# A change to a kernel

A Trainium2 kernel in Tile. Each change is traced through the code before it is run; then its result is given, and at the end why.

## The inputs

From the reference program:

~~~python
D_MODEL = 1024
BATCH = 1
SEQ = 512
DEPTH = 1
GRID_W = 64
D_MIX = D_MODEL
EPS = 1e-6
CONV_W = 256
CONV_K = 3
NA_HEADS = 4
NA_DH = 64
NA_W = NA_HEADS * NA_DH
NA_KH = 8
NA_KW = 16
GDN_HEADS = 4
GDN_DK = 128
GDN_DV = 128
GDN_W = GDN_HEADS * GDN_DV
GDN_CONV_K = 3
GDN_CHUNK = 64
GDN_QKV = 2 * GDN_HEADS * GDN_DK + GDN_W
IN_SPLITS = (CONV_W, CONV_W, CONV_W, NA_W, NA_W, NA_W, GDN_QKV, GDN_W, 2 * GDN_HEADS, 2 * GDN_HEADS)
D_IN = 3 * CONV_W + 3 * NA_W + GDN_QKV + GDN_W + 4 * GDN_HEADS
N_GROUPS = 4
EXPERTS_PER_GROUP = 8
N_EXPERTS = N_GROUPS * EXPERTS_PER_GROUP
TOP_K = 2
D_EXPERT = 512
MOE_BLOCK = 256
CHUNK = 64
HEAD_DIM = 64
N_HEADS_FOX = 8
N_HEADS_CHUNK = 8
WIDTH_FOX = N_HEADS_FOX * HEAD_DIM
WIDTH_CHUNK = N_HEADS_CHUNK * HEAD_DIM
LEFT_CHUNKS = 8
BAND_CHUNKS = LEFT_CHUNKS + 1
REL_CLIP = 128
Q_BLOCK = 128
D_FF = 2816
CONV_WIDTH = 3
LN_EPS = 1e-5
N_MOD = 6
PROJ_COLS = sum(PROJ_SIZES)
_drawn_inputs = setup_inputs
def setup_inputs(seed=0):
    out = dict(first_inputs(seed))
    for name, value in second_inputs(seed + 1).items():
        if name != "x":
            out[name + "_2"] = value
    return out
def setup_inputs(seed=0):
    import zlib
    import numpy as np
    out = dict(_drawn_inputs(seed))
    spreads = {}
    factors = {'norm_mix_w': 4.857,
     'norm_ffn_w': 15.078,
     'na_rpb': 50.373,
     'gdn_a_log': 2.99,
     'gdn_norm_w': 41.841,
     'router_group_b': 64.0,
     'router_expert_b': 64.0,
     'rel_bias_2': 5.837,
     'conv_b_2': 8.0,
     'b_ada_2': 6.537,
     'ln1_b_2': 5.416,
     'ln2_b_2': 5.681}
    for name, (base, spread) in spreads.items():
        noise = np.random.default_rng([zlib.crc32(name.encode()), seed]).standard_normal(out[name].shape)
        drawn = base * np.exp(spread * noise) if base else spread * noise
        out[name] = __import__('jax').numpy.asarray(drawn.astype(out[name].dtype))
    for name, factor in factors.items():
        out[name] = (out[name] * factor).astype(out[name].dtype)
    return out
~~~

## The kernel

This version passes the check below. Parts that the changes do not touch are left out, as marked.

~~~python
import math
from contextlib import ExitStack, contextmanager
import concourse.bass as bass
import concourse.tile as tile
from concourse import bass_utils, mybir
from concourse._compat import with_exitstack
F32 = mybir.dt.float32
F32R = mybir.dt.float32r
BF16 = mybir.dt.bfloat16
I32 = mybir.dt.int32
AF = mybir.ActivationFunctionType
OP = mybir.AluOpType
AX = mybir.AxisListType
P = 128
T = 512
D = 1024
KT = D // P
NTT = T // P
NEG = -1.0e30
CAP = 64
NE = 32
NS, NS2, NS3 = 3, 5, 2
XLAG = 2
NPRE = 4
NOV = 2
# ... lines 26 to 42 stand in the diff
WB = 4
LEAD = 12.0
LA = 4
AE = (0, 0, 1, 1)
QB, PTB, NCB = 12, 4, 4
NR = T // CAP - 1
# ... lines 49 to 58 left out
def order_tiles(spec):
    c, out = {}, []
    for ch in spec:
        i = c[ch] = c.get(ch, -1) + 1
        out.append(("g", "kqv".index(ch), i) if ch in "kqv" else ("c", i // 3, i % 3) if ch == "c" else (ch, i, 0))
    return out
TILES = order_tiles(ORD)
_COLS = {}
# ... lines 67 to 73 stand in the diff
_ROWS = {}
_n = 0
for _name, _w in (("dtb", 8), ("alog", 8), ("rbias", 36), ("bf", 8), ("iota", 32), ("e512", 32)):
    _ROWS[_name] = (_n, _n + _w)
    _n += _w
NROW = _n
_CM = {n: i for i, n in enumerate(("LT", "GT", "LE", "GE", "L16", "L32", "L64"))}
NCM = len(_CM)
class Plan:
    def __init__(self):
        self.st, self.now, self.at = [], 0.0, {}
    def add(self, prio, gen, after=0.0):
        self.st.append([prio, len(self.st), self.now + after, gen, ()])
        self.st.sort(key=lambda s: s[:2])
    def done(self, name, after=0.0):
        self.at[name] = self.now + after
    def run(self):
        while self.st:
            best, soon = None, 1e9
            for s in self.st:
                if any(n not in self.at for n in s[4]):
                    continue
                r = max([s[2]] + [self.at[n] for n in s[4]])
                if r <= self.now:
                    best = s
                    break
                soon = min(soon, r)
            if best is None:
                assert soon < 1e9, [(s[0], s[4]) for s in self.st]
                self.now = soon
                continue
            c = next(best[3], None)
            if c is None:
                self.st.remove(best)
            elif isinstance(c[0], str):
                best[4], best[2] = c, self.now
            else:
                self.now += c[0]
                best[2], best[4] = self.now + c[1], ()
def run_all(*gens):
    for g in gens:
        for _ in g:
            pass
@with_exitstack
def kernel_body(ctx: ExitStack, tc: tile.TileContext, a: dict, out, dbg=None, stop=99):
    nc = tc.nc
    PSUM = bass.MemoryType.PSUM
    def open_pool(name, stack=None, **kw):
        s = ExitStack() if stack is None else stack
        return s, s.enter_context(tc.tile_pool(name=name, bufs=1, reuse_waits="tile", **kw))
    const = ctx.enter_context(tc.tile_pool(name="const", bufs=1))
    stream = ctx.enter_context(tc.tile_pool(name="stream", bufs=NS))
    ps = ctx.enter_context(tc.tile_pool(name="ps", bufs=8, space=PSUM))
    small = ctx.enter_context(tc.tile_pool(name="small", bufs=3))
    dpool = ctx.enter_context(tc.tile_pool(name="rows_dram", bufs=1, space=bass.MemoryType.DRAM))
    uid = [0]
    def nm(s):
        uid[0] += 1
        return f"{s}_{uid[0]}"
    def bank():
        return ps.tile([P, 512], F32, tag="b", name=nm("b"))
    def wtile(src, pool=None, tag="ws"):
        kw = {"xs": {"bufs": 2}, "kg": {"bufs": 1}, "we": {"bufs": NE4}}.get(tag, {})
        t = (pool or stream).tile([P, 2048], F32, tag=tag, name=nm(tag), **kw)
        n = 1
        for x in src.shape[1:]:
            n *= x
        v = t[:, :n]
        if len(src.shape) == 4:
            v = v.rearrange("p (a b c) -> p a b c", a=src.shape[1], b=src.shape[2])
        elif len(src.shape) == 3:
            v = v.rearrange("p (a b) -> p a b", a=src.shape[1])
        nc.sync.dma_start(v, src)
        return v
    def mm(o, l, r, start, stop):
        nc.tensor.matmul(o, l, r, start=start, stop=stop)
    def stt(o, i0, s, i1, op0, op1, **kw):
        return nc.vector.scalar_tensor_tensor(o, i0, s, i1, op0=op0, op1=op1, **kw)
    def tt(o, i0, i1, op, eng=None):
        (eng or nc.vector).tensor_tensor(o, i0, i1, op)
    def ts_(o, i0, s1, s2, op0, op1=None, eng=None):
        if op1 is None:
            (eng or nc.vector).tensor_scalar(o, i0, s1, None, op0=op0)
        else:
            (eng or nc.vector).tensor_scalar(o, i0, s1, s2, op0=op0, op1=op1)
    def f32v(x):
        return x.bitcast(F32)
    ENG = (mybir.EngineType.PE, mybir.EngineType.DVE, mybir.EngineType.Activation)
# ... lines 162 to 165 left out
    def in_order(chain=True, ENG=ENG):
        traced = nc.cur_bb.bb.instructions
        last = traced[-1]
        yield
        n = next(k for k in reversed(range(len(traced))) if traced[k] is last) + 1
        prev = {}
        for i in reversed(traced[:n]):
            if i.engine in ENG and i.engine not in prev:
                prev[i.engine] = i
                if len(prev) == len(ENG):
                    break
        for i in traced[n:]:
            if i.engine in ENG:
                if i.engine in prev:
                    order(i, prev[i.engine])
                if chain:
                    prev[i.engine] = i
# ... lines 183 to 188 left out
    ident = const.tile([P, P], F32, name="ident")
    ones = const.tile([P, P], F32, name="ones")
# ... lines 191 to 195 left out
    def col(n, i=None, w=1):
        s, e = _COLS[n]
        return cols[:, s:e] if i is None else cols[:, s + i:s + i + w]
# ... lines 199 to 206 left out
    def row_dram(colv, n, pool, scale=1.0):
        tp = bank()
        nc.tensor.transpose(tp[0:n, 0:colv.shape[0]], colv, ident)
        t = pool.tile([n, P], F32, name=nm("rt"))
# ... lines 211 to 247 left out
    def square(pool, t):
        s_ = pool.tile([P, T], F32, tag="sq", name=nm("sq"), bufs=3)
# ... lines 250 to 260 left out
        for _ in range(3):
# ... lines 262 to 264 left out
    def split(hi, lo, src, leng=None):
        nc.scalar.copy(hi, src)
        tt(lo, src, f32v(hi), OP.subtract, leng)
    class Act:
        def __init__(self, pool, n, tag, bufs):
            self.hi, self.lo = [], []
            for _ in range(n):
                self.hi.append(pool.tile([P, T], F32R, tag=tag, name=nm(tag), bufs=bufs))
                self.lo.append(pool.tile([P, T], F32R, tag=tag, name=nm(tag), bufs=bufs))
    def wsplit(pool, src, shape, bufs, leng=None):
# ... lines 275 to 302 left out
        nc.scalar.activation(t1, t1, AF.Exp, scale=-1.0)
# ... lines 304 to 314 left out
    def c2(name, shape=(P, T), dt=F32):
        return CN.tile(list(shape), dt, tag="t2", name=nm(name), bufs=8)
    def c4(name, shape, dt=F32R):
        return c4p[1].tile(list(shape), dt, tag="w4", name=nm(name), bufs=2 * NW)
    def csplit(src, shape, leng=None):
# ... lines 320 to 325 left out
        nc.scalar.activation(t, x, AF.Tanh, scale=0.5)
# ... lines 327 to 336 left out
    def ada(pool, wname, mod, b, w=None):
        w = wtile(a[wname][b]) if w is None else w
        for j in range(2):
            sc = pool.tile([P, D], BF16, tag="adascr", name=nm("adascr"))
# ... lines 341 to 362 left out
        def tile(shape, dt, tag=None, name=None, bufs=None):
            return ht(tag or name, dt)
# ... lines 365 to 375 left out
    def begin_front():
# ... lines 377 to 413 left out
        rs = small.tile([P, NTT], F32, tag="rs", name=nm("rs"), bufs=2)
# ... lines 415 to 475 left out
            ada_next.append((wn_, md, b, wtile(a[wn_][b]) if wn_ != "c2" else None))
# ... lines 477 to 479 left out
        for _ in range(n):
# ... lines 481 to 496 left out
    def nat_out():
# ... lines 498 to 506 left out
        for jp in range(2):
            nv = ht("nv").rearrange("p (j f) -> p j f", j=2)
            for i in range(2):
                src = nvd[:, 16 * (2 * jp + i):16 * (2 * jp + i) + 16, :].rearrange("r c f -> c r f")
# ... lines 511 to 537 left out
        nc.scalar.activation(o, src, AF.Copy, scale=taps[1])
# ... lines 539 to 547 left out
    def post_nqk(i, o):
        t = na["qk"[i % 2]][i // 2] = c2("nqk")
        nc.scalar.activation(t.rearrange("p (c r) -> p r c", r=8), o.rearrange("p (r c) -> p r c", r=8), AF.Copy,
                             scale=(1.0 if i % 2 else 0.125))
# ... lines 552 to 558 left out
    def post_kqv2(kind, h, cv):
# ... lines 560 to 574 left out
        sc = 1.0 if kind == 0 else float(P)
# ... lines 576 to 599 left out
    def na_units():
# ... lines 601 to 603 left out
        def finish(x):
# ... lines 605 to 613 left out
            for t in range(t0, t1 + 1):
                d_, s_ = PT[t][:, (i - first[t]) * P:(i - first[t] + 1) * P], tp[:, (t - t0) * P:(t - t0 + 1) * P]
# ... lines 616 to 637 left out
        for h in range(4):
# ... lines 639 to 641 left out
            PT = [ht("PT") for _ in range(4)]
# ... lines 643 to 681 left out
    def prep(h):
        C = hs[h]
# ... lines 684 to 718 left out
        X = F1.tile([64, 16, 16], F32, tag="Xb", name=nm("Xb"), bufs=1)
# ... lines 720 to 728 left out
        XT = F1.tile([64, 16, 16], F32, tag="XbT", name=nm("XbT"), bufs=1)
# ... lines 730 to 745 left out
    def levels(h):
        C = hs[h]
        for n in ("L16", "L32", "L64"):
            bt = []
            for d in range(2):
# ... lines 751 to 753 left out
                BT = ht4("BT")
# ... lines 755 to 757 left out
            for d in range(2):
                X, XT, BT = C["X"][d], C["XT"][d], bt[d]
# ... lines 760 to 770 left out
                    nc.tensor.transpose(o[:, c * P:(c + 1) * P], C["X"][d][:, c], ident)
# ... lines 772 to 776 left out
    def scan(h):
        C = hs[h]
        Y = C["Y"]
        yield from need("v%d" % h)
        oN = ht4("oN")
        S = [None, None]
# ... lines 783 to 816 left out
                    Sn = F1.tile([P, P], F32, tag="S%d" % d, name=nm("S"), bufs=2)
# ... lines 818 to 854 left out
    def chain(*gs):
        for g_ in gs:
            yield from g_
# ... lines 858 to 918 left out
    def na_all():
        yield from need("m%d" % ORD.rindex("n"))
        yield 0.0, 2.0
        for _ in na_units():
            yield 1.5, L_NA
    with in_order(False, (mybir.EngineType.SP,)):
# ... lines 925 to 928 left out
        plan.run()
# ... lines 930 to 935 left out
    moe = ExitStack()
    stream2 = moe.enter_context(tc.tile_pool(name="stream2", bufs=NS2, reuse_waits="tile"))
    moe, M = open_pool("moe", moe)
# ... lines 939 to 942 left out
    class C2:
        @staticmethod
        def tile(shape, dt, tag=None, name=None, bufs=None):
            return c2(tag or name, shape, dt)
# ... lines 947 to 964 stand in the diff
    m0, M0 = open_pool("moe0")
    wr = M0.tile([P, KT, 64], F32, name="wr")
    nc.sync.dma_start(wr, a["w_r"])
    msk = M0.tile([P, P], F32, name="msk")
    nc.sync.dma_start(msk, a["cmat"][:, 1, :])
    codes = M0.tile([P, NR + 2, NE], F32, name="codes")
    nc.sync.dma_start(codes.rearrange("p r e -> p (r e)"), a["codes"].broadcast_to([P, (NR + 2) * NE]))
    xt = [M.tile([P, 4, T], F32, tag="xs", name=nm("xt"), bufs=2) for _ in range(2)]
# ... lines 973 to 975 left out
    xb = big.rearrange("p a b -> p (a b)").rearrange("p (j f) -> p j f", j=NTT)
    xsum = RunSum(C2, KT)
# ... lines 978 to 983 left out
    def x1_turn(m):
        tp = bank()
        for j in range(NTT):
            nc.tensor.transpose(tp[:, j * P:(j + 1) * P], xt[m][:, j * P:(j + 1) * P], ident)
        for jp in range(2):
            src = tp[:, jp * 256:jp * 256 + 256].rearrange("p (j f) -> p j f", j=2)
            d_ = xb[:, 2 * jp:2 * jp + 2, m * P:(m + 1) * P]
            if jp or m >= KT - XLAG:
# ... lines 992 to 997 stand in the diff
                w = st["wo"] if m == 0 else wtile(a["w_outT"][m // 2])
            wh, wl = wo_ahead.pop(0) if wo_ahead else csplit(w[:, m % 2], [P, KT, P])
            o = proj_T(wh, wl, yA, KT, KO)
            stt(xt[m], o, mods[:, 16 + m:17 + m], xt[m], OP.mult, OP.add)
            xsum.add(square(C2, xt[m]))
        if m == 0:
            with in_order(False):
                sel = M0.tile([P, 36], F32, name="sel")
                tt(sel, ident[:, 0:36], ident[:, 64:100], OP.add)
                stt(ab[:, 8:16], mods[:, 32:40], 1.0, col("nffn"), OP.add, OP.mult)
                pc = bank()
                for k in NT8:
                    mm(pc[:, 0:36], mods[:, 24 + k:25 + k].to_broadcast([P, P]), wr[:, k, 0:36], k == 0, k == KT - 1)
                lg0 = M0.tile([P, 36], F32, name="lg0")
                tt(lg0, pc[:, 0:36], row("rbias"), OP.add)
                tt(wr, wr, ab[:, 8:16][:, :, None].to_broadcast([P, KT, 64]), OP.mult)
                nc.sync.dma_start(G2, row_dram(mods[:, 40:48], 8, C2).broadcast_to([P, D]))
        if m >= XLAG:
# ... lines 1016 to 1021 stand in the diff
        for m in range(KT - XLAG, KT):
            x1_turn(m)
        dump("x1n", xb)
        m0.close()
        moe.close()
        ya.close()
# ... lines 1028 to 1033 stand in the diff
    for j in range(NTT):
        mm(pt[:, j * 36:(j + 1) * 36], pls[:, j * P:(j + 1) * P], sel, True, True)
    lg = M0.tile([P, NTT, 36], F32, name="lg")
    tt(lg, pt[:, :144].rearrange("p (j e) -> p j e", j=NTT), rs[:, :, None].to_broadcast([P, NTT, 36]), OP.mult)
# ... lines 1038 to 1043 stand in the diff
    def bcl(x, w):
        return x.to_broadcast([P, NTT, w])
    def first_max(vals, w, mx, oh):
        nc.vector.tensor_reduce(mx[:, :, 0], vals, axis=AX.X, op=OP.max)
        t = s3("fm", w)
        idx = s3("ix")
        io = row("iota")[:, None, :w].to_broadcast([P, NTT, w])
        tt(t, vals, bcl(mx, w), OP.is_lt)
        stt(t, t, 1000.0, io, OP.mult, OP.add)
        nc.vector.tensor_reduce(idx[:, :, 0], t, axis=AX.X, op=OP.min)
        tt(oh, io, bcl(idx, w), OP.is_equal)
# ... lines 1055 to 1059 left out
    ts_(pen, og, 1.0, -NEG, OP.subtract, OP.mult)
    tt(el.rearrange("p j (q e) -> p (j q) e", q=4), lg[:, :, 4:36].rearrange("p j (q e) -> p j q e", q=4),
       pen.rearrange("p j q -> p (j q)")[:, :, None].to_broadcast([P, NTT * 4, 8]), OP.add)
# ... lines 1063 to 1067 left out
    Ab = M0.tile([P, NTT, 32], BF16, name="Ab")
    tt(Ab, A1, A2, OP.add)
    ltb = M0.tile([P, P], BF16, name="ltb")
    nc.vector.tensor_copy(ltb, msk)
    onb = M0.tile([P, P], BF16, name="onb")
    nc.vector.tensor_copy(onb, ones)
# ... lines 1074 to 1080 left out
    key = s3("key", 32)
    tt(key, pr_[:, :128].rearrange("p (j e) -> p j e", j=NTT),
       row("e512")[:, None, :].to_broadcast([P, NTT, 32]), OP.add)
    for i, A in enumerate((A1, A2)):
        t = s3("kt", 32)
# ... lines 1086 to 1152 stand in the diff
        nc.gpsimd.indirect_dma_start(out=yd[:, :], out_offset=bass.IndirectOffsetOnAxis(ap=ri[:np_, h:h + 1], axis=0),
                                     in_=Y[:np_], in_offset=None, bounds_check=2 * T - 1, oob_is_err=False)
    seq, nis = list(WSEQ), [0]
# ... lines 1156 to 1163 stand in the diff
        if c != "x":
            seq.append(c)
        pool, tag = {"s": (stream, "ws"), "t": (stream2, "ws2"), "u": (st3[0], "ws3"), "x": (M, "xs"), "k": (M, "kg"),
                     "e": (EX, "we")}[c]
        return wtile(src, pool, tag)
    def wexp(src):
        return ahead.pop(0) if ahead else issue(src)
# ... lines 1171 to 1175 left out
    def order_w(us_):
        for i, u in enumerate(us_):
            for q in range(2):
                yield from wreq(u, q)
            if i:
                yield from wreq(us_[i - 1], 2)
        yield from wreq(us_[-1], 2)
    def static(e):
        return lambda: [[a[n][e, q] for q in range(2)] for n in ("ew1", "ew3", "ew2")]
# ... lines 1185 to 1193 stand in the diff
        nc.vector.tensor_reduce(pg[:, :, 0], eg4, axis=AX.X, op=OP.add)
        nc.vector.reciprocal(pg, pg)
        gt = M.tile([P, 2, NTT], F32, name="gt")
        ex = s3("ex")
        tt(ex, m2, m1, OP.subtract)
# ... lines 1199 to 1202 left out
        tt(gt[:, 0, :], pg[:, :, 0], dn[:, :, 0], OP.mult)
        tt(gt[:, 1, :], gt[:, 0, :], ex[:, :, 0], OP.mult)
        dump("K", K)
        dump("gt", gt)
    def expert(xs, sl, u, wexp=wexp):
        n = sl.stop - sl.start
        r = [slice(0, n), slice(P - n, P)]
        b = [bank(), bank()]
        for kh in range(2):
            w1, w3 = [wexp(x) for x in wreq(u, kh)]
            for i in range(4):
                k = 4 * kh + i
                mm(b[0][r[0], :], xs[:, k, sl], w1[:, i, :], k == 0, k == KT - 1)
                mm(b[1][r[1], :], xs[:, k, sl], w3[:, i, :], k == 0, k == KT - 1)
            if kh == 0:
                yield
        s_, g_ = c2("sil", (n, 512)), c2("ge", (n, 512))
        nc.scalar.activation(s_, b[0][r[0], :], AF.Silu)
        tt(g_, s_, b[1][r[1], :], OP.mult)
        yield
        tp = bank()
        for k in range(4):
            nc.tensor.transpose(tp[:, k * n:(k + 1) * n], g_[:, k * P:(k + 1) * P], ident[0:n, 0:n])
        gT = c2("gT", (P, 4 * n)).rearrange("p (k s) -> p k s", k=4)
        nc.scalar.copy(gT.rearrange("p k s -> p (k s)"), tp[:, :4 * n])
        yield
        b = [bank(), bank()]
        w2s = wreq(u, 2)
        for kh in range(2):
            w2 = wexp(w2s[kh])
            for i in range(2):
                k = 2 * kh + i
                for q in range(2):
                    mm(b[q][r[q], :], gT[:, k, :], w2[:, i, q * 512:(q + 1) * 512], k == 0, k == 3)
        yield [b[q][r[q], :] for q in range(2)]
# ... lines 1238 to 1248 stand in the diff
            tt(Y[r, f_], b[q], G2[r, f_], OP.mult)
    def evac_y(b, Yh, Yl, gsl, r, leng):
        for q in range(2):
            y, f_ = c2("y")[r], slice(q * 512, (q + 1) * 512)
            stt(y, b[q], gsl[r], G2[r, f_], OP.mult, OP.mult)
            split(Yh[r, f_], Yl[r, f_], y, leng)
    def scatter(Yh, Yl, S, js=range(NTT)):
        for j in js:
            for q in range(2):
                f_ = slice(q * 512, (q + 1) * 512)
                b = bank()
                mm(b, S[:, j * P:(j + 1) * P], Yh[:, f_], True, False)
                mm(b, S[:, j * P:(j + 1) * P], Yl[:, f_], False, True)
                tt(xb[:, j, f_], xb[:, j, f_], b, OP.add)
# ... lines 1263 to 1265 left out
                            max_val=NE - 1, engines=(mybir.EngineType.SP,))
        return [[a[n][bass.ds(ev, 1), q].rearrange("o p a b -> (o p) a b") for q in range(2)]
                for n in ("ew1", "ew3", "ew2")]
    late = []
    def results(u, b):
# ... lines 1271 to 1279 stand in the diff
        if "Y" not in ps_:
            ps_["Y"] = out_tile()
        evac(b, ps_["Y"], r)
        if r.stop == P:
            send(ps_["Y"], made[ps_["grp"]][2]["ri"], ps_["h"])
# ... lines 1285 to 1293 stand in the diff
            h(0)
            x = expert(u["xs"](), u["sl"], u)
            next(x)
            h(1)
            if prev:
                next(prev[1])
            h(2)
            next(x)
            h(3)
            if prev:
                results(prev[0], next(prev[1]))
                if "after" in prev[0]:
                    prev[0]["after"]()
            prev = u, x
        end(prev)
    def listing():
        with tc.issue_after(last[0].ins):
            cntf = M0.tile([P, NE], F32, name="cntf")
            nc.vector.tensor_copy(cntf, pr_[:, 128:160])
            ones_r = M0.tile([P, NR * NE], F32, name="ones_r")
            nc.vector.memset(ones_r, 1.0)
            where = M0.tile([P, NR + 2, NE], F32, name="where")
            fl = M0.tile([P, NR, NE], F32, name="fl")
            for r in range(NR):
                ts_(fl[:, r, :], cntf, float(CAP * (r + 1)), None, OP.is_gt)
            two, one, nt, no = [M0.tile([P, NE], F32, name="l%d" % i) for i in range(4)]
# ... lines 1320 to 1326 left out
            ts_(nt, nt, -2.0, float(NSG + 2 * NOV + 1), OP.mult, OP.add)
            tt(nt, nt, two, OP.mult)
            ex1 = M0.tile([P, NE], F32, name="ex1")
            ts_(ex1, no, -float(NSG + 1), 0.0, OP.add, OP.max)
# ... lines 1331 to 1333 left out
            ts_(ex1, where[:, 0, :], float(NSG), None, OP.is_gt)
            stt(where[:, 1, :], where[:, 0, :], 1.0, ex1, OP.add, OP.mult)
            tt(fl[:, 0, :], fl[:, 0, :], two, OP.subtract)
            flf = fl.rearrange("p r e -> p (r e)")
            run = M0.tile([P, NR * NE], F32, name="run")
            nc.vector.tensor_tensor_scan(run, ones_r, flf, 0.0, OP.mult, OP.add)
            stt(where[:, 2:, :].rearrange("p r e -> p (r e)"), run, float(NB), flf, OP.add, OP.mult)
            entc = M0.tile([P, 1], F32, name="entc")
            wf_ = where.rearrange("p r e -> p (r e)")
            stt(wf_, wf_, col("pos1"), codes.rearrange("p r e -> p (r e)"), OP.is_equal, OP.mult, accum_out=entc)
            nc.vector.tensor_copy(olist, bc_rows(entc, 1)[:, :P])
            oef = M0.tile([P, P], F32, name="oef")
# ... lines 1346 to 1380 stand in the diff
                evac(next(x), Y, slice(0, CAP))
                send(Y, ix["ri"], 0, CAP)
    groups = [[{"w": static(e), "n": CAP} for e in range(NPRE)]]
    for p0 in seq_g:
        g_ = []
        for p in range(p0, min(p0 + 4, NB)):
            if p < NSG:
                g_.append({"w": lambda p=p: dyn(p), "n": CAP})
# ... lines 1389 to 1411 stand in the diff
        at = 0
        pairs = [{"grp": n, "h": h} for h in range(2)]
        for i, u in enumerate(g_):
            u["xs"] = lambda n=n: made[n][0]
# ... lines 1416 to 1429 stand in the diff
            t = EX.tile([P, 2048], F32, tag="we", name=nm("yb"), bufs=NE4).rearrange("p (i f) -> p i f", i=2)
            nc.gpsimd.dma_start(t, yd.rearrange("(i j p) f -> j p i f", i=2, j=NTT)[j])
            ts.append(t)
        yield
        for j in range(NTT):
            for i in range(2):
# ... lines 1436 to 1463 stand in the diff
        nc.sync.dma_start(t, a[n].broadcast_to([P, D]))
        return t
    def mrow(pool, c, n):
        t = pool.tile([P, D], F32, name=nm(n))
        for i in range(2):
            nc.scalar.copy(t[:, i * 512:(i + 1) * 512], bc_rows(c[:, 4 * i:4 * i + 4]))
        return t
    def sc1(n, bufs=4):
        return small.tile([P, 1], F32, tag=n, name=nm(n), bufs=bufs)
# ... lines 1473 to 1475 left out
    def turned(act, us, A, B, pool, j0=0, share=9):
        n = len(us) * P
        w_ = slice(j0 * P, j0 * P + n)
        for k in NT8:
            tp = bank()[:, :n]
            for j, u in enumerate(us):
                nc.tensor.transpose(tp[:, j * P:(j + 1) * P], u[:, k * P:(k + 1) * P], ident)
            t = pool.tile([P, n], F32, tag="ntmp", name=nm("ntmp"), bufs=3)
            nc.scalar.activation(act.hi[k][:, w_], tp, AF.Identity, scale=A[:, k:k + 1], bias=B[:, k:k + 1])
            ts_(t, tp, A[:, k:k + 1], B[:, k:k + 1], OP.mult, OP.add)
            tt(act.lo[k][:, w_], t, f32v(act.hi[k][:, w_]), OP.subtract, None if k % share == share - 1 else nc.gpsimd)
# ... lines 1487 to 1489 left out
    if stop <= 4:
        run_all(scatter(*late.pop()))
        dump("x2n", xb)
# ... lines 1493 to 1520 left out
    def scaled(j):
        nmu, v, _ = sums[j]
# ... lines 1523 to 1528 left out
    NG = 8
    wcnt, w2ahead = [0], {}
    def w2_split(i):
        if i % 2 == 0:
            st["w2"] = wtile(a["w_in2T"][i // 2])
        wcnt[0] += 1
        return wsplit(B2, st["w2"][:, i % 2], (KT, P), WB, nc.gpsimd if wcnt[0] % 3 == 0 else None)
    def tile_T(i):
        wh, wl = w2ahead.pop(i, None) or w2_split(i)
        return proj_T(wh, wl, hB, KT)
    v1w = []
    v1p = [[bank() for _ in range(2)] for _ in range(2)]
    def v1_split(hf, w, leng):
        for kp in range(4):
            wh = YA.tile([P, 2, 256], F32R, tag="yA", name=nm("v1"), bufs=16)
            wl = YA.tile([P, 2, 256], F32R, tag="yA", name=nm("v1"), bufs=16)
            split(wh, wl, w[:, 2 * kp:2 * kp + 2], leng)
            v1w.append((wh, wl))
            yield
    def v1_mm(js):
        for hf in range(2):
            for k in NT8:
                wh, wl = [x[:, k % 2] for x in v1w[4 * hf + k // 2]]
                for j in js:
                    t = slice(j * P, (j + 1) * P)
                    for n, (x_, w_) in enumerate(((hB.hi, wh), (hB.lo, wh), (hB.hi, wl))):
                        nc.tensor.matmul(v1p[hf][j // 2][:, j % 2 * 256:j % 2 * 256 + 256], x_[k][:, t], w_,
                                         start=k == 0 and n == 0 and j % 2 == 0, stop=k == KT - 1 and n == 2,
                                         skip_group_check=True)
                if k % 2:
# ... lines 1559 to 1566 stand in the diff
        dram = b2.enter_context(tc.tile_pool(name="dram", bufs=1, space=bass.MemoryType.DRAM))
        x2d = dram.tile([P, NTT, D], F32, name="x2d")
        lf = B2.tile([P, NTT, 8], F32, name="lf")
        cum = B2.tile([P, NTT, 8], F32, name="cum")
        bx, BX = open_pool("BX")
        tr_ = {}
        def get(c):
            if c not in tr_:
                if c in "ABD":
                    tr_[c] = v1_mm({"A": [0], "B": [1], "D": [2, 3]}[c])
# ... lines 1577 to 1580 left out
        for c in SEQ1.split():
            if len(c) == 2:
                {"S": lambda t: run_all(scatter(*last2, [t])), "B": begin, "M": moments, "R": root, "C": scaled}[c[0]](int(c[1]))
            elif c == "s":
                next(s_, None)
# ... lines 1586 to 1588 left out
            else:
                next(get(c), None)
        assert all(next(g_, 0) == 0 for g_ in tr_.values())
    nc.scalar.activation(rx, rx, AF.Sqrt)
# ... lines 1593 to 1606 left out
    def proj_v(br):
# ... lines 1608 to 1614 left out
        for hf in range(2):
            wv = wtile(a["w_v2"][br, hf])
# ... lines 1617 to 1688 left out
    def attention():
# ... lines 1690 to 1716 left out
        for br in (1, 0):
            q = qkv[br]
            for hp in range(4):
                nb, PT = [], []
                for hh in range(2):
                    h = 2 * hp + hh
                    n_ = BA.tile([P, T], F32, tag="ncb", name=nm("ncb"), bufs=NCB)
                    if br == 0:
                        r_ = q["cum"].rearrange("o (j h p) -> o h j p", j=NTT, p=P)[:, h]
# ... lines 1726 to 1729 left out
                    PT.append(BA.tile([P, 1280], F32, tag="PT", name=nm("PT"), bufs=PTB))
# ... lines 1731 to 1763 left out
        for i, _ in enumerate(main):
# ... lines 1765 to 1817 left out
    def mm_tok(o, act, k, j, wh, wl, first, last_):
        s_ = slice(j * P, (j + 1) * P)
# ... lines 1820 to 1823 left out
        t = pool.tile([P, 512], F32, tag="gt", name=nm("gt"), bufs=2)
# ... lines 1825 to 1875 left out
    def up_half(w, o, pair):
        s_ = slice(256 * pair, 256 * pair + 256)
# ... lines 1878 to 1939 left out
    def gf_tile():
        ngf[0] += 1
        if ngf[0] % (16 + NG) < 16:
            return B2.tile([P, T], F32R, tag="hB", name=nm("gf"), bufs=16)
        return B2.tile([P, T], F32R, tag="gate", name=nm("gf"), bufs=NG)
# ... lines 1945 to 1998 left out
    with in_order():
        for j in range(NTT):
            for i, wh, wl in ws:
                mm_tok(o[j], gf, i, j, wh, wl, False, i == NH - 1)
            y = xb[:, j, halves[1]]
            stt(y, o[j], 1.0, y, OP.mult, OP.add, accum_out=s2[:, j, 1:2])
            nmu, v = spread(B6, xb[:, j], [s2[:, j, i:i + 1] for i in range(2)])
            t = B6.tile([P, D], F32, tag="un", name=nm("un"), bufs=2)
            stt(t, xb[:, j], nmu, lng, OP.add, OP.mult)
            root_(v)
            nc.vector.reciprocal(v, v)
            for h_ in halves:
                stt(xb[:, j, h_], t[:, h_], v, lnb[:, h_], OP.mult, OP.add)
                nc.sync.dma_start(out[j][:, h_], xb[:, j, h_])
    b2.close()
def layout(i):
    import numpy as np
    f = np.float32
    A = lambda n: np.asarray(i[n])
    def ftile(w):
        k, n = w.shape
        return w.reshape(k // P, P, n // P, P).transpose(2, 1, 0, 3)
    def slab(t, n=2):
        m = t.shape[0]
        return t.reshape(m // n, n, *t.shape[1:]).transpose(0, 2, 1, 3, 4)
    def fcol(v):
        return v.reshape(-1, P).T
    r = {}
    r["xT"] = A("x")[0].T.reshape(KT, P, T).transpose(1, 0, 2)
    keyc = (np.arange(P) // 64 * 512 + np.arange(P) % 64)[:, None]
    cv = {"c": fcol(A("c")[0]), "c2": fcol(A("c_2")[0]), "nmix": fcol(A("norm_mix_w")[0]),
          "nffn": fcol(A("norm_ffn_w")[0]), "bada": fcol(A("b_ada")[0]), "bada2": fcol(A("b_ada_2")[0]),
# ... lines 2031 to 2037 stand in the diff
          "iota": np.arange(32).astype(f),
          "e512": (512 * np.arange(32)).astype(f)}
    r["pat"] = (np.arange(256) // 64 * 512 + np.arange(256) % 64).astype(f)[None]
    r["codes"] = (512 * np.arange(NE)[None] + CAP * np.array([0, 1] + list(range(1, NR + 1)))[:, None]).astype(f).reshape(1, -1)
    r["rows"] = np.concatenate([rv[n] for n in _ROWS])[None]
    r["tokr"] = np.arange(1, T + 1).astype(f)[None]
    pi, ji = np.arange(P)[:, None], np.arange(P)[None, :]
    x_ = pi ^ ji
    mats = [pi == ji, pi < ji, pi > ji, pi <= ji, pi >= ji] + [(x_ >= s) & (x_ < 2 * s) & (pi > ji) for s in (16, 32, 64)]
    r["cmat"] = np.stack(mats, axis=1).astype(f)
    r["eye"] = np.broadcast_to(np.eye(16, dtype=f), (64, 16, 16))
    for n, w, c in (("wada", "w_ada", "c"), ("wada2", "w_ada_2", "c_2")):
        t = A(w)[0].T.reshape(48, P, D)
        if n == "wada":
            t = t[[i for k in range(8) for i in (k, 8 + k)] + list(range(16, 48))]
        r[n] = t.reshape(24, 2, P, D).transpose(0, 2, 1, 3)
    r["crow"], r["crow2"] = A("c"), A("c_2")
    w = A("w_in")[0]
    CB, CC, CX, NQ, NK, NV, GQ, GK, GV, GZ, GA = 0, 256, 512, 768, 1024, 1280, 1536, 2048, 2560, 3072, 3584
    r["w_nv"] = w[:, NV:NV + 256].reshape(KT, P, 256).transpose(1, 0, 2)
    r["w_gab"] = w[:, GA:GA + 16].reshape(KT, P, 16).transpose(1, 0, 2)
    st = {"n": lambda i, _: (NQ, NK)[i % 2] + 128 * (i // 2), "g": lambda k, h: (GK, GQ, GV)[k] + 128 * h,
          "c": lambda j, w_: (CC, CX, CB)[w_] + 128 * j, "z": lambda h, _: GZ + 128 * h}
    starts = [st[t](x, y) for t, x, y in TILES]
    r["w_inT"] = slab(ftile(np.concatenate([w[:, s:s + P] for s in starts], axis=1)))
    r["w_outT"] = slab(ftile(A("w_out")[0]))
    rpb = A("na_rpb")[0]
    cidx = np.arange(64)
# ... lines 2066 to 2118 left out
~~~

## The check

Each version is built for the chip and then run in the instruction-level simulator with its race detector on. The run must end, and the outputs must be finite and agree with the reference within bounds. A version can fail by a data race, a semaphore race, a deadlock, NaN or inf, wrong values, a read of memory that it has not written, or a refusal by the build. The simulator fills memory that was never written with NaN and refuses most reads of bytes that still belong to an earlier tile. Tile gives a tile its slot at its first write; tiles of one tag take their slots in the order in which the code first writes them, while other ready work may be reordered; a deadlock over slots is found when the kernel is built.

## Change 1, to the kernel above

~~~diff
--- before.py
+++ after.py
@@ -26,17 +26,14 @@
 NSG = NE - NPRE - NOV
 NB = NSG + 2 * NOV
 seq_g = [0, 4, NSG - 2, 8, NSG + 2, 12, 16, 20]
-NLOOP = 6
-LASTP = 22
 NE4 = 4
 NLATE = 28
-WSEQ = "tttttkxssseeee"
-U_AT = (15, 16)
-PLAN_F = {0: [(0, 0, 0, 0), (0, 1, 1, 0), (1, 1, 1, 1), (1, 1, 1, 1)],
-          4: [(1, 0, 1, 0), (0, 0, 0, 0), (1, 1, 1, 1), (1, 1, 1, 1)],
+WSEQ = "tttttkssseeee"
+ONEHOT = 3
+PLAN_F = {4: [(1, 0, 1, 0), (0, 0, 0, 0), (1, 1, 1, 1), (1, 1, 1, 1)],
           3: [(1, 0, 1, 0), (1, 1, 1, 1), (1, 1, 1, 1)],
           1: [(1, 1, 0, 4)]}
-SEQ1 = ("S0 B0 S1 M0 B1 R0 S2 M1 C0 B2 R1 S3 M2 C1 B3 R2 " + "a " * 9 + "M3 C2 R3 C3 s s s s " + "A b " * 9 + "B d " * 9 +
+SEQ1 = ("S0 B0 S1 M0 B1 R0 S2 M1 C0 s s B2 R1 S3 M2 C1 s s B3 R2 " + "a " * 9 + "M3 C2 R3 C3 s s s s " + "A b " * 9 + "B d " * 9 +
         "w " + "D " * 9)
 W2A = (8, 9, 10)
 SHARE = 3
@@ -67,7 +64,7 @@
 _n = 0
 for _name, _w in (("c", 8), ("c2", 8), ("nmix", 8), ("nffn", 8), ("bada", 48), ("bada2", 48), ("conva", 6),
                   ("gconv", 36), ("gnorm", 1),
-                  ("cw2", 132), ("cb2", 44), ("keycol", 2), ("pos1", 1)):
+                  ("cw2", 132), ("cb2", 44), ("keycol", 2), ("pos1", 1), ("rt", 24)):
     _COLS[_name] = (_n, _n + _w)
     _n += _w
 NCOL = _n
@@ -947,18 +944,12 @@
     K = M.tile([P, 2, NTT], F32, name="K")
     ud = dpool.tile([T, D], F32, name="ud")
     yd = dpool.tile([2 * T, D], F32, name="yd")
-    rt = M.tile([P, NTT, 2, 2], F32R, name="rt")
-    rtg = M.tile([P, NTT, 2, 4], F32R, name="rtg")
+    rt = M.tile([P, NTT, 2, 9], BF16, name="rt")
     tokr = M.tile([P, T], F32, name="tokr")
     nc.sync.dma_start(tokr, a["tokr"].broadcast_to([P, T]))
-    for j in range(NTT):
-        for r_ in (rt, rtg):
-            for i in range(2):
-                ts_(r_[:, j, i, 0:1], col("pos1"), float(P * j), None, OP.add)
-                ts_(r_[:, j, i, 1:2], col("pos1"), 0.0, float(T * i), OP.mult, OP.add)
+    nc.scalar.copy(rt[:, :, :, 0:3], col("rt").rearrange("p (j i n) -> p j i n", j=NTT, i=2))
     olist = M.tile([P, P], F32, name="olist")
     oint = M.tile([P, 2, P], I32, name="oint")
-    kco = M.tile([P, NB // 2], F32, name="kco")
     G2 = M.tile([P, D], F32, name="G2")
     pat = M.tile([P, 256], F32, name="pat")
     nc.sync.dma_start(pat, a["pat"].broadcast_to([P, 256]))
@@ -992,6 +983,8 @@
                 nc.scalar.copy(d_, src)
             else:
                 nc.vector.tensor_copy(d_, src)
+    def rows_out(m0_, m1_):
+        nc.sync.dma_start(ud.rearrange("(j p) f -> p j f", p=P)[:, :, m0_ * P:m1_ * P], xb[:, :, m0_ * P:m1_ * P])
     for m in range(KT + XLAG):
         if m < KT:
             if m % 2 == 0:
@@ -1016,6 +1009,8 @@
             x1_route(m - XLAG)
             if m < KT:
                 x1_turn(m - XLAG)
+                if m == KT - 1:
+                    rows_out(0, KT - XLAG)
     rs = small.tile([P, NTT], F32, tag="rs", name=nm("rs"), bufs=2)
     rsqrt(rs, xsum.cols(), 1.0 / D, 1e-6)
     if stop <= 2:
@@ -1028,6 +1023,12 @@
         c4p[0].close()
         cmn.close()
         return
+    def parts(n, x):
+        r_ = small.tile([P, NTT, 2], F32, tag="prt", name=nm("prt"))
+        for i in range(3):
+            nc.gpsimd.tensor_copy(rt[:, :, :, n + i], r_ if i else x)
+            if i < 2:
+                tt(r_, r_ if i else x, rt[:, :, :, n + i], OP.subtract, nc.gpsimd)
     pls = c2("pls")
     nc.scalar.copy(pls, pl)
     pt = bank()
@@ -1038,6 +1039,8 @@
     tt(lg, lg, lg0[:, None, :].to_broadcast([P, NTT, 36]), OP.add)
     for m in range(KT - XLAG, KT):
         x1_turn(m)
+    rows_out(KT - XLAG, KT)
+    parts(3, rs[:, :, None].to_broadcast([P, NTT, 2]))
     dump("lg", lg)
     def s3(n, w=1, pool=M0):
         return pool.tile([P, NTT, w], F32, name=nm(n))
@@ -1086,67 +1089,65 @@
         tt(t, key, A, OP.mult)
         nc.vector.tensor_reduce(K[:, i, :], t, axis=AX.X, op=OP.add)
     def group(p0):
-        sl = M.tile([P, 256], F32, tag="slots", name=nm("slots"), bufs=1)
+        sl = c2("slots", (P, 256))
         tt(sl.rearrange("p (b s) -> p b s", b=4), olist[:, p0:p0 + 4][:, :, None].to_broadcast([P, 4, CAP]),
            pat[:, None, 0:CAP].to_broadcast([P, 4, CAP]), OP.add)
-        return make_xs(sl, 1 if p0 == NSG + 2 else 2, rtg if p0 == seq_g[-1] else rt)
+        return make_xs(sl, 1 if p0 == NSG + 2 else 2)
     ya.close()
     c4p[0].close()
     ex_, EX = open_pool("ex", side="right")
     xg = [EX.tile([P, D], F32, name="xg%d" % h) for h in range(2)]
     for h in range(2):
         nc.gpsimd.memset(xg[h], 0.0)
-    y_first = [EX.tile([P, D], F32, tag="y", name=nm("y"), bufs=2)]
-    for j in range(NTT):
-        for i in range(2):
-            f_ = slice(i * 512, (i + 1) * 512)
-            u = c2("xr")
-            nc.scalar.activation(u, xb[:, j, f_], AF.Copy, scale=rs[:, j:j + 1])
-            nc.scalar.dma_start(ud[j * P:(j + 1) * P, f_], u)
+    oh_ = [EX.tile([P, NTT, 256], BF16, name="oh%d" % i) for i in range(2)]
     def evac_x(o, b, m):
         A, B = ab[:, 8 + m:9 + m], mods[:, 24 + m:25 + m]
         if m % 2:
             nc.scalar.activation(o, b, AF.Identity, scale=A, bias=B)
         else:
             ts_(o, b, A, B, OP.mult, OP.add)
-    def make_xs(slots, nh=2, r_=None, np_=P):
+    def make_xs(slots, nh=2, n=9, np_=P):
         xs = M.tile([P, KT, 256], F32, tag="xs", name=nm("xs"), bufs=2)
         ix = {}
-        return xs, fill_xs(slots, xs, nh, r_ or rt, np_, ix), ix
+        return xs, fill_xs(slots, xs, nh, n, np_, ix), ix
     last = [None]
-    def fill_xs(slots, xs, nh, r_, np_, ix):
+    def fill_xs(slots, xs, nh, n, np_, ix):
         w = nh * P
-        oh = [EX.tile([P, NTT, 256], F32R, tag="oh", name=nm("oh"), bufs=2) for _ in range(2)]
         for j in range(NTT):
             for i in range(2):
-                ts_(oh[i][:, j, :w], slots[:, :w], K[:, i, j:j + 1], None, OP.is_equal)
+                ts_(oh_[i][:, j, :w], slots[:, :w], K[:, i, j:j + 1], None, OP.is_equal)
         yield
-        n = r_.shape[3]
         b = bank()[:, :2 * n].rearrange("p (h n) -> p h n", h=2)
         for h in range(nh):
             for j in range(NTT):
                 for i in range(2):
-                    mm(b[:, h], oh[i][:, j, h * P:(h + 1) * P], r_[:, j, i], j == 0 and i == 0, j == NTT - 1 and i == 1)
-        sc = small.tile([P, 2, n], F32, tag="sc", name=nm("sc"), bufs=2)
+                    mm(b[:, h], oh_[i][:, j, h * P:(h + 1) * P], rt[:, j, i, :n], j == 0 and i == 0, j == NTT - 1 and i == 1)
+        sc = small.tile([P, 3, 2], F32, tag="sc", name=nm("sc"))
         e = small.tile([P, 2], F32, tag="se", name=nm("se"), bufs=2)
         gi = small.tile([P, 2], I32, tag="gi", name=nm("gi"), bufs=2)
         ri = M.tile([P, 2], I32, tag="ri", name=nm("ri"), bufs=3)
-        nc.vector.tensor_copy(sc[:, :nh], b[:, :nh])
-        ts_(e[:, :nh], sc[:, :nh, 0], 0.0, 4096.0, OP.is_equal, OP.mult)
-        stt(gi[:, :nh], sc[:, :nh, 0], -1.0, e[:, :nh], OP.add, OP.add)
-        tt(e[:, :nh], e[:, :nh], sc[:, :nh, 1], OP.add)
-        last[0] = stt(ri[:, :nh], sc[:, :nh, 0], -1.0, e[:, :nh], OP.add, OP.add)
-        ix["ri"], ix["sc"] = ri, sc
+        dg = M.tile([P, 2, P], F32, tag="dg", name=nm("dg"), bufs=1)
+        nc.vector.tensor_reduce(sc[:, 0, :nh], b[:, :nh, 0:2], axis=AX.X, op=OP.add)
+        ts_(e[:, :nh], sc[:, 0, :nh], 0.0, 4096.0, OP.is_equal, OP.mult)
+        stt(gi[:, :nh], sc[:, 0, :nh], -1.0, e[:, :nh], OP.add, OP.add)
         for h in range(nh):
             nc.gpsimd.indirect_dma_start(out=xg[h][:np_], out_offset=None, in_=ud[:, :],
                                          in_offset=bass.IndirectOffsetOnAxis(ap=gi[:np_, h:h + 1], axis=0),
                                          bounds_check=T - 1, oob_is_err=False)
+        nc.vector.tensor_reduce(sc[:, 1, :nh], b[:, :nh, 3:6], axis=AX.X, op=OP.add)
+        for h in range(nh):
+            ts_(dg[:, h], ident, sc[:, 1, h:h + 1], None, OP.mult)
+        tt(e[:, :nh], e[:, :nh], b[:, :nh, 2], OP.add)
+        last[0] = stt(ri[:, :nh], sc[:, 0, :nh], -1.0, e[:, :nh], OP.add, OP.add)
+        if n > 6:
+            nc.vector.tensor_reduce(sc[:, 2, :nh], b[:, :nh, 6:9], axis=AX.X, op=OP.add)
+        ix["ri"], ix["sc"] = ri, sc
         yield
         for m in NT8:
             b = bank()[:, :256]
             w = (nh - 1) * P + np_
             for h in range(nh):
-                nc.tensor.transpose(b[:, h * P:h * P + np_], xg[h][:np_, m * P:(m + 1) * P], ident[:np_, :np_])
+                mm(b[:, h * P:h * P + np_], xg[h][:np_, m * P:(m + 1) * P], dg[:np_, h, :np_], True, True)
             evac_x(xs[:, m, :w], b[:, :w], m)
             yield
     def send(Y, ri, h, np_=P):
@@ -1156,8 +1157,6 @@
     ahead, st3 = [], [None]
     def issue(src, skip=""):
         nis[0] += 1
-        if nis[0] in U_AT:
-            seq.insert(0, "u")
         skip += "e" if nis[0] > 6 * NE - NLATE else ""
         i = next(i for i, c in enumerate(seq) if c not in skip)
         c = seq.pop(i)
@@ -1185,9 +1184,10 @@
     wq = order_w([{"w": static(e)} for e in range(NPRE)])
     for _ in WSEQ:
         ahead.append(issue(next(wq)))
-    xs, fill0, ix = make_xs(pat)
-    for _ in range(6):
-        next(fill0)
+    xl = M.tile([P, KT, 256], F32, tag="xs", name="xl", bufs=2)
+    made = {0: make_xs(pat, n=6)}
+    next(made[0][1])
+    next(made[0][1])
     with tc.issue_after(last[0].ins):
         tt(eg4, gl, bcl(gmx, 4), OP.subtract)
         nc.scalar.activation(eg4, eg4, AF.Exp)
@@ -1238,11 +1238,9 @@
     def slot_side(sc):
         S = c2("S", dt=F32R)
         ts_(S, tokr, sc[:, 0:1], None, OP.is_equal)
-        gsl = small.tile([P, 1], F32, tag="gsl", name=nm("gsl"))
-        tt(gsl, sc[:, 2:3], sc[:, 3:4], OP.add)
-        return S, gsl
+        return S, sc[:, 2:3]
     def out_tile():
-        return y_first.pop() if y_first else EX.tile([P, D], F32, tag="y", name=nm("y"), bufs=2)
+        return EX.tile([P, D], F32, tag="y", name=nm("y"), bufs=3)
     def evac(b, Y, r):
         for q in range(2):
             f_ = slice(q * 512, (q + 1) * 512)
@@ -1271,9 +1269,9 @@
         ps_, r = u["pair"], u["rows"]
         if u["last"]:
             if "Y" not in ps_:
-                ps_["S"], ps_["Y"] = slot_side(made[ps_["grp"]][2]["sc"][:, ps_["h"]]), \
-                    [EX.tile([P, D], F32R, tag="y" if ps_["h"] else "oh", name=nm("Yp"), bufs=2) for _ in range(2)]
-            evac_y(b, *ps_["Y"], ps_["S"][1], r, None if ps_["h"] else nc.gpsimd)
+                ps_["S"], ps_["Y"] = slot_side(made[ps_["grp"]][2]["sc"][:, :, ps_["h"]]), \
+                    [EX.tile([P, D], F32R, tag="y", name=nm("Yp"), bufs=3) for _ in range(2)]
+            evac_y(b, *ps_["Y"], ps_["S"][1], r, nc.gpsimd if u["last"] < ONEHOT else None)
             if r.stop == P:
                 late.append((*ps_["Y"], ps_["S"][0]))
             return
@@ -1285,9 +1283,8 @@
     def run(us_):
         prev = None
         def end(p):
-            if p[0]["last"]:
-                nc.scalar.activation(small.tile([P, 1], F32, tag="warm", name=nm("warm")), ones[:, 0:1], AF.Sqrt)
             next(p[1])
+            nc.scalar.activation(small.tile([P, 1], F32, tag="warm", name=nm("warm")), ones[:, 0:1], AF.Sqrt)
             results(p[0], next(p[1]))
         for u in us_:
             h = u.get("hook", lambda i: None)
@@ -1346,35 +1343,25 @@
             ts_(oef, olist, 1.0 / 512, -0.5 + 1.0 / 1024, OP.mult, OP.add)
             nc.vector.tensor_copy(oint[:, 0, :], oef)
             ts_(oint[:, 1, 0:1], run[:, NR * NE - 1:NR * NE], float(NB), None, OP.add)
-            for i in range(2):
-                r = slice(CAP * i, CAP * i + CAP)
-                ts_(kco[r], olist[r, 0:NB].rearrange("p (n i) -> p i n", i=2)[:, i], col("keycol", 0)[r], -512.0 * i,
-                    OP.add, OP.add)
             dump("olist", olist)
             dump("oint", oint[:, 0, :])
     def rows_():
         listing()
         m0.close()
         st3[0] = moe.enter_context(tc.tile_pool(name="stream3", bufs=NS3, reuse_waits="tile"))
-        for i in range(2):
-            g_ = small.tile([P, NTT], F32, tag="gr", name=nm("gr"))
-            nc.scalar.copy(rtg[:, :, i, 2], gt[:, i, :])
-            tt(g_, gt[:, i, :], f32v(rtg[:, :, i, 2]), OP.subtract)
-            nc.vector.tensor_copy(rtg[:, :, i, 3], g_)
-    def beyond(nxt_us):
-        for src, _ in zip(order_w(nxt_us), range(len(WSEQ) - 1)):
-            ahead.append(issue(src, "u"))
+        parts(6, gt.rearrange("p i j -> p j i"))
+    def beyond():
         if a.get("_over", True):
             nov = nc.values_load(oint[0:1, 1, 0:1], min_val=NB, max_val=NB + 2 * T // CAP - 1)
             with tc.For_i(NB, nov, 1) as it:
                 u = {"w": dyn(it)}
                 kb = small.tile([P, 1], F32, tag="gsl", name=nm("kb"))
                 nc.vector.tensor_copy(kb, olist[:, bass.ds(it, 1)])
-                sl = M.tile([P, 256], F32, tag="slots", name=nm("sl"), bufs=1)
+                sl = c2("sl", (P, 256))
                 ts_(sl, pat, kb, None, OP.add)
-                xo, fill, ix = make_xs(sl, 1, None, CAP)
-                run_all(fill)
-                x = expert(xo, slice(0, CAP), u, lambda src: wtile(src, st3[0], "ws3"))
+                ix = {}
+                run_all(fill_xs(sl, xl, 1, 9, CAP, ix))
+                x = expert(xl, slice(0, CAP), u, lambda src: wtile(src, st3[0], "ws3"))
                 for _ in range(3):
                     next(x)
                 Y = out_tile()
@@ -1389,23 +1376,15 @@
             elif (p - NSG) % 2 == 0:
                 g_.append({"w": lambda p=p: dyn(p), "n": P})
         groups.append(g_)
-    made = {0: (xs, fill0, ix)}
     def hook(g_, i):
         def steps(q):
-            if g_ == 0 and i == 0:
-                if q == 2:
-                    run_all(made[0][1])
-                if q == 3:
-                    rows_()
-                return
             if i == 0 and q == 1:
                 run_all(made[g_][1])
             k = g_ + 1
-            n = PLAN_F[len(groups[g_]) if g_ else 0][i][q]
-            if k < len(groups) and n:
+            if k < len(groups):
                 if k not in made:
                     made[k] = group(seq_g[k - 1])
-                for _ in range(n):
+                for _ in range(PLAN_F[len(groups[g_])][i][q]):
                     next(made[k][1], None)
         return steps
     for n, g_ in enumerate(groups):
@@ -1416,14 +1395,16 @@
             u["sl"] = slice(at, at + u["n"])
             u["rows"] = slice(at % P, at % P + u["n"])
             u["pair"] = pairs[at // P]
-            u["last"] = n == len(groups) - 1
             u["hook"] = hook(n, i)
             at += u["n"]
+    flat_us = [u for g_ in groups for u in g_]
+    for i, u in enumerate(flat_us):
+        u["last"] = max(0, (i - (len(flat_us) - 2 * ONEHOT)) // 2 + 1)
     def zero_rows():
         z = out_tile()
         nc.gpsimd.memset(z, 0.0)
-        for h in range(2):
-            send(z, made[len(groups) - 1][2]["ri"], h)
+        for u in flat_us[-2 * ONEHOT::2]:
+            send(z, made[u["pair"]["grp"]][2]["ri"], u["pair"]["h"])
     def come_back():
         ts = []
         for j in range(NTT):
@@ -1436,28 +1417,27 @@
                 stt(xb[:, j], ts[j][:, i], gt[:, i, j:j + 1], xb[:, j], OP.mult, OP.add)
             yield
     back = come_back()
-    def last_hook(i):
+    def last_hook(i, h):
         def steps(q):
-            if i == 0 and q == 1:
-                run_all(made[len(groups) - 1][1])
-            if i == 2 and q > 1 or i == 3 and q < 2:
+            h(q)
+            if i == 2 and q > 2 or i == 3 and q < 3:
                 next(back)
-            if i == 3:
+            if i % 2:
                 if not q:
                     st["S"] = scatter(*late.pop())
                 next(st["S"])
         return steps
-    flat_us = [u for g_ in groups for u in g_]
-    n0 = sum(len(g_) for g_ in groups[:1 + NLOOP])
     for i in range(4):
-        flat_us[i - 4]["hook"] = last_hook(i)
+        flat_us[i - 4]["hook"] = last_hook(i, flat_us[i - 4]["hook"])
+    flat_us[-8]["after"] = zero_rows
+    flat_us[-7]["after"] = lambda: next(back)
+    rows_()
+    run_all(made[0][1])
+    beyond()
+    seq[:0] = "x" + "u" * NS3
+    M.tile([P, KT, 256], F32, tag="xs", name="xl2", bufs=2)
     with in_order():
-        run(flat_us[:n0])
-    beyond(flat_us[n0:])
-    flat_us[-7]["after"] = zero_rows
-    flat_us[-5]["after"] = lambda: next(back)
-    with in_order():
-        run(flat_us[n0:])
+        run(flat_us)
     run_all(back)
     def drow(pool, n):
         t = pool.tile([P, D], F32, name=nm(n))
@@ -1559,8 +1539,7 @@
                     yield
     with in_order():
         wv = [wtile(a["w_v2"][1, hf]) for hf in range(2)]
-        run_all(v1_split(0, wv[0], nc.gpsimd))
-        s_ = v1_split(1, wv[1], None)
+        s_ = chain(v1_split(0, wv[0], nc.gpsimd), v1_split(1, wv[1], None))
         moe.close()
         b2, B2 = open_pool("B2")
         hB = Act(B2, KT, "hB", 16)
@@ -2031,7 +2010,11 @@
           "conva": fcol(A("conv_a_w")[0].reshape(-1)), "gconv": fcol(A("gdn_conv_w")[0].reshape(-1)),
           "gnorm": fcol(A("gdn_norm_w")[0]), "cw2": fcol(A("conv_w_2")[0].reshape(-1)),
           "cb2": fcol(A("conv_b_2")[0]), "keycol": np.concatenate([keyc, keyc + 1024], axis=1).astype(f),
-          "pos1": (np.arange(P) + 1.0).astype(f)[:, None]}
+          "pos1": (np.arange(P) + 1.0).astype(f)[:, None],
+          "rt": np.stack([np.arange(1, T + 1).reshape(NTT, 1, P).repeat(2, 1) // 256 * 256,
+                          np.arange(1, T + 1).reshape(NTT, 1, P).repeat(2, 1) % 256,
+                          np.array([0, T])[None, :, None] + np.zeros((NTT, 2, P))],
+                         axis=-1).transpose(2, 0, 1, 3).reshape(P, 24).astype(f)}
     r["cols"] = np.concatenate([cv[n] for n in _COLS], axis=1)
     rv = {"dtb": A("gdn_dt_bias")[0].reshape(-1), "alog": A("gdn_a_log")[0].reshape(-1),
           "rbias": np.concatenate([A("router_group_b")[0], A("router_expert_b")[0]]), "bf": A("b_f_2")[0],
~~~

### Trace

1. The diff, hunk by hunk.
- Constants: `WSEQ` loses `x` (13 letters), `ONEHOT = 3`, `PLAN_F[0]` goes, `SEQ1` gains four `s`.
- `_COLS` and `layout`: new `rt`, 24 columns.
- `rt` becomes BF16 [P,4,2,9]; `rtg` and `kco` go.
- `rows_out` sends `xb` to `ud` unscaled, in two DMAs.
- `parts` splits a value into three bf16 columns on GpSimd.
- `group`: `slots` comes from `c2`; `oh_` is two fixed BF16 tiles.
- `fill_xs`: reduces out of PSUM, new `dg` (bufs=1), transposes become matmuls against `dg`.
- `issue`: `U_AT` goes. New `xl` on tag `xs`; `made[0]` uses n=6.
- `slot_side`, `out_tile`, `results`: tag `y` has 3 slots and holds every `Yp`.
- `end`: the Sqrt is unconditional.
- `rows_`, `beyond`: the dynamic loop moves before all experts and fills `xl`.
- Hooks: `last` covers six units, the `after` marks move to -8 and -7, `seq[:0] = "x" + "u" * NS3`, unwritten `xl2`, one `run`.
- `v1_split` calls are chained.

2. Writers of `rt`. Columns 0:3 come from `nc.scalar.copy`; values are 0, 256, 512 or below 256, all exact in bf16. Columns 3:6 come from `parts(3, ...)` after `rsqrt(rs, ...)`. Group 0 reads `rt[:, j, i, :n]` with n=6, so it avoids 6:9. `parts(6, ...)` in `rows_()` precedes `beyond()` and `run`, the first n=9 readers. GpSimd operands `r_`, `rs`, `gt`, `rt` are all SBUF.

3. PSUM in `fill_xs`. Does the h=1 start spoil h=0 in the same bank? The Trainium skill (PSUM — Partial Sum Buffer) states that a first matmul clears written-bits, not data; h=0 finishes its eight matmuls before h=1 starts. The same holds for `mm(..., dg[:np_, h, :np_], True, True)`. `tt(e, e, b[:, :nh, 2])` has one PSUM input, on VectorE. `sc[:, 2]` stays unwritten for group 0 (`if n > 6`), and only `last` units reach `slot_side`.

4. `ud` and the scale. `rows_out(0, 6)` follows `x1_turn(5)` at m=7; `rows_out(6, 8)` follows the last two turns. All 1024 columns are written before the first gather. `dg = ident * sc[:,1]` restores `rs` per gathered row; an empty slot gets 0 times a finite `xg` (`memset(xg[h], 0.0)`).

5. Unit count. NSG = 26, NB = 30. Groups: 4 static, then p0 = 0, 4, 24, 8, 28, 12, 16, 20 give 4, 4, 3, 4, 1, 4, 4, 4. Total 32 units, 192 weight tiles, which agrees with `6 * NE`.

6. Weight order in `run`. u0 takes 1-4; u1 takes 5-8, then u0's w2 takes 9-10; u2 takes 11-12 at kh=0 and 13-14 at kh=1. `ahead` holds 13, so `wexp` calls `issue` first for tile 14. After 13 issues `seq` has rotated back to `WSEQ`; with the prefix it reads `x u u t...`. Tile 14, the `w3` of u2 at kh=1, goes to `(M, "xs")`, bufs=2. The body of `wreq` is left out; the order follows from `order_w` and `expert`.

7. First writes on tag `xs`, in code order. The two `xt` tiles end with `x1_turn`. Group 0's `xs` is written in `run_all(made[0][1])`. `xl` is written inside the `For_i` and is finished after it. `xl2` has no write, so it takes no slot. Group 0 now uses `PLAN_F[4]`: i=0 gives (1,0,1,0), the one-hot step and the gather step; i=1 gives nothing; i=2, q=0 runs m=0, where `evac_x(xs[:, m, :w], ...)` first writes group 1's `xs`. That is `h(0)` of u2, and it takes the slot `xl` left.

8. Is there a slot for tile 14? Its DMA is traced in the second `next(x)` of u2, after `h(2)`, so it is written after group 1's `xs`. Slot one holds group 0's `xs`, read by `mm(b[0]..., xs[:, k, sl], ...)` through u3. Slot two holds group 1's `xs`, read through unit 7. `with in_order(): run(flat_us)` chains the TensorE instructions in traced order, so u3's matmuls follow u2's `mm(b[1]..., w3[:, i, :])`, which needs tile 14. Tile 14 waits on u3, u3 on u2, u2 on tile 14. The cycle is closed on every schedule.

9. Tag `we` (NE4 = 4). `x` is not re-appended, so from issue 15 the cycle is `uu ttttt k sss eeee`, length 15. `e` falls on 26-29, then every 15: 41-44, ..., 161-164. The skip starts at `nis[0] > 6 * NE - NLATE` = 164, so 161-164 still use `e`.

10. When do the `yb` tiles arrive? `flat_us[-7]["after"]` fires while unit -6 (index 26) runs, after `results(prev...)`. Issues by then: 27×4 + 26×2 = 160. The first `next(back)` writes four `yb` tiles, all four `we` slots. Their readers, `stt(xb[:, j], ts[j][:, i], ...)`, start at `i == 2 and q > 2`, in unit -2. Unit -5 needs tiles 161-164 on `we`; its `tt(g_, s_, ...)` precedes those `stt` in the chained VectorE order. This is a second slot cycle. The former mark at -5 fired at 172, beyond the skip.

11. Tag `y`, 3 slots. `last` is 1,1,2,2,3,3 for units -6 to -1. `z` and the Y of pair (-8,-7) are sent before pair 1's two `Yp` are written at the end of unit -5. Pair 1 joins `late` at the end of -4, and `last_hook` i=1 calls `next(st["S"])` four times before `results` writes pair 2. Pair 2 is scattered at i=3 before pair 3 is written. The yield of `scatter` is left out; at one j per call no more than two `Yp` are live.

12. `zero_rows` runs in unit -7 and reads group 8's `ri`, written at i=0, q=2 of group 7, one unit earlier. `dg` with bufs=1: each group's eight turns finish (`run_all(made[g_][1])` at i=0, q=1 at the latest) before the next group's second step rewrites it; for the one-unit plan (1,1,0,4) the `run_all` line precedes the q=1 step.

13. Remaining places. `s_` holds 8 yields and `SEQ1` now has 2+2+4 = 8 `s` before the first `A`. The unconditional Sqrt reads `ones`, long written. The SBUF total cannot be formed from the printed lines; `y` grows 4 KiB, the one-hot tiles shrink 4 KiB, `dg` adds 1 KiB and `slots` frees 1 KiB. How the builder treats the unwritten `xl2` is not printed.

14. Weighing. Values, operands and first reads close in steps 2-4, 11 and 12. Two slot cycles remain, both fixed by code order. The `xs` cycle of step 8, in unit 2, is met first; the `we` cycle of step 10 would stop the kernel even without it. A deadlock over slots is found at build time, so the forecast is a deadlock, with a refusal over space or `xl2` as the lesser alternative.

Verdict before the run: it deadlocks (chance of passing: 5 in 100).

### Result

The version deadlocked.

~~~text
DeadlockException: Deadlock detected!
Tile xs_1018_4443 (needed by I-4444, InstDMACopy from kernel.py::143) is waiting for a slot of tag 'xs' of pool 'moe' (bufs=2); all of that tag's slots are held by xs_940_4001, xs_991_4304.
Tile we_1069_4676 (needed by I-4677, InstDMACopy from kernel.py::143) is waiting for a slot of tag 'we' of pool 'ex' (bufs=4); all of that tag's slots are held by we_1060_4631, we_1065_4647, we_1066_4653, we_939_3998.
If the tiles on a line above must be live at the same time, raise bufs= for their tag or give some of them another tag.
  line 2097, in kernel: with _tile.TileContext(nc) as tc:
~~~

## Trying a fix

Step 8: `xs_1018_4443` is tile 14, shut out by group 0's `xs_940_4001` and group 1's `xs_991_4304`. The `we` line follows: `we_939_3998` is likely tile 13, stuck beside tile 14, so `we_1069_4676` waits. Step 10's separate `we` cycle stays hidden and needs repair too.

~~~diff
--- before.py
+++ after.py
@@ -28,5 +28,5 @@
 seq_g = [0, 4, NSG - 2, 8, NSG + 2, 12, 16, 20]
 NE4 = 4
-NLATE = 28
+NLATE = 32
 WSEQ = "tttttkssseeee"
 ONEHOT = 3
@@ -1437,4 +1437,5 @@
     seq[:0] = "x" + "u" * NS3
     M.tile([P, KT, 256], F32, tag="xs", name="xl2", bufs=2)
+    ahead.append(issue(next(wq)))
     with in_order():
         run(flat_us)
~~~

Tile 14 now takes the slot that `xl` leaves, before group 1's `xs`, whose first write waits for u2's second matmul half. Those matmuls need only earlier results and six open banks of eight. With `NLATE` at 32, tiles 161-164 skip `we`, leaving its four slots to `yb`. No new space is taken. The unprinted SBUF total, left-out bodies and the unwritten `xl2` remain risks, yet passing is more likely than not. Chance of passing: 66 in 100.

The patched version passed the check.

The run confirms that issuing tile 14 before `run` cures the `xs` cycle for the check; the patched version was not run on a chip. The change stays whole, but group 1's first `evac_x` now waits for unit 2's readers of tile 14. A plan for group 0 that starts that write in unit 3 would be another place. The early issue was not run with `NLATE = 28`, so the need for `NLATE = 32` rests on the count of step 10.

## Why change 1 failed

The rule comes from the message: a tile gets no slot while all `bufs` slots of its tag are held, so the last reader of at least one holder must not wait for the tile that wants the slot. In the patched version group 0's `xs` is still read after tile 14, but `xl` leaves the other slot free. Before the change, `WSEQ` put `x` at tile 7, issued ahead and used in unit 1, so its readers came before group 1's first `xs` write in unit 2.

On a chip. The build stops while the instructions are being ordered, so no program exists and nothing reaches a chip.

The trace in hindsight. Step 8 decided it, on the counts of steps 6 and 7; the message shows a weight DMA waiting on two `xs` holders. The `we` line names weight tiles, not the `yb` cycle of step 10. That cycle recounts correctly (27×4 + 26×2 = 160, threshold 164), but no run met it. Settled by the pass: the unwritten `xl2` did no harm, and the patched version, which keeps the same tiles, was not refused for space. Step 6 rested on the left-out `wreq`, step 7 on left-out readers of `xt`, step 11 on the left-out yield of `scatter`.

To carry over. When a change moves the first write or the last read of a tile in a shared tag, list that tag's first writes in code order against `bufs`. Then check, for each tile that must wait, that at least one holder's last reader is not behind a reader of the waiting tile, through `in_order` or through its data.
